# Two transformer blocks: stick-breaking attention, MLP, chunked attention, pooling, gated FFN

A Trainium2 kernel in Tile, and a series of changes to it. Each change is traced through the code, then its result is given.

The kernel streams every weight matrix as a list of `Unit` objects; each is loaded by `nc.sync`, units 0 and 1 into `raw0` tiles and the others into a `raw` tile, and split into `hi` and `lo` parts by the scalar and vector engines (for unit `BF + 2`, scalar and GpSimd). TensorE multiplies these parts with activations that are split in the same way and accumulates mostly in the four `acc` banks of `psa`, while transposes, scores and broadcasts use the four `aux` banks of `psx`. Residual tiles `resT[n, t]` hold 128 tokens by 512 features, and most other intermediates share the 50 slots of the `ring` pool. One Python loop over the units fixes the order on each engine: at step `i` it runs deferred evacuations and tasks at places "A", "B" and "C", then the unit's products, then the tasks of place "E". Semaphores follow from tile accesses, and a tile takes its slot at its first write and gives it back after its last access.

## The inputs

The reference program's inputs, by name, type and shape:

~~~text
x: float32 [1, 256, 2048]
positions: int32 [1, 256]
norm_mix: float32 [1, 2048]
norm_mlp: float32 [1, 2048]
final_norm: float32 [2048]
sb_w_qkv: float32 [1, 2048, 6144]
sb_w_o: float32 [1, 2048, 2048]
hg_w_in: float32 [0, 2048, 8192]
hg_lb_logits: float32 [1, 2048]
hg_g_norm: float32 [0, 128]
hg_w_o: float32 [0, 2048, 2048]
mla_w_dkv: float32 [0, 2048, 1344]
mla_q_norm: float32 [0, 768]
mla_kv_norm: float32 [0, 512]
mla_w_uq: float32 [0, 768, 3072]
mla_w_ukv: float32 [0, 512, 4096]
mla_w_o: float32 [0, 2048, 2048]
mlp_w1: float32 [1, 2048, 8192]
mlp_w2: float32 [1, 8192, 2048]
pre_mix_g_2: float32 [1, 2048]
w_in_2: float32 [1, 2048, 4096]
rel_bias_2: float32 [1, 8, 257]
pool_w_2: float32 [1, 4, 256, 256]
pool_scale_2: float32 [1, 1024]
w_o_2: float32 [1, 2048, 2048]
post_mix_g_2: float32 [1, 2048]
pre_ffn_g_2: float32 [1, 2048]
w_up_2: float32 [1, 2048, 11264]
conv_w_2: float32 [1, 3, 11264]
conv_b_2: float32 [1, 11264]
w_down_2: float32 [1, 5632, 2048]
post_ffn_g_2: float32 [1, 2048]
~~~

## The kernel

This version passes the check below.

~~~python
from contextlib import ExitStack
import concourse.bass as bass
import concourse.tile as tile
from concourse import mybir
from concourse._compat import with_exitstack
from concourse.masks import make_identity
F32 = mybir.dt.float32
F32R = mybir.dt.float32r
AF = mybir.ActivationFunctionType
ALU = mybir.AluOpType
AX = mybir.AxisListType
P = 128
T = 256
D = 2048
KD = D // P
NC = D // 512
HEADS1 = 16
HEADS2 = 8
NQ = 4
F2 = 5632
FC = 4
FT = F2 // P // FC
FTILES = 2 * FC * FT
EPS = 1e-6
RING = 50
GROUP = 8
BLK = 128
CHUNK = 64
HALVES = (slice(0, 256), slice(256, 512))
class Unit:
    def __init__(self, src, blocks, width, mm, evac):
        self.src = src
        self.blocks = blocks
        self.width = width
        self.mm = mm
        self.evac = evac
        self.acc = None
        self.halves = []
    def w(self, j):
        for a, b, hi, lo in self.halves:
            if a <= j < b:
                s = slice((j - a) * self.width, (j - a + 1) * self.width)
                return hi[:, s], lo[:, s]
        raise IndexError(j)
@with_exitstack
def tile_two_blocks(ctx: ExitStack, tc: tile.TileContext, xT, x_tok, w_q_k, w_v, w_o, w1, w2,
                    w_q_k2, w_u2, w_v2, w_pool, w_o2, w_up, w_down,
                    g_mix, vecs, g_fin, g_post, g_post2, rel, out):
    nc = tc.nc
    V, A, G, PE = nc.vector, nc.scalar, nc.gpsimd, nc.tensor
    const = ctx.enter_context(tc.tile_pool(name="const", bufs=1))
    wp = ctx.enter_context(tc.tile_pool(name="wp", bufs=3))
    ring = ctx.enter_context(tc.tile_pool(name="ring", bufs=RING))
    tmp = ctx.enter_context(tc.tile_pool(name="tmp", bufs=1))
    psa = ctx.enter_context(tc.tile_pool(name="psa", bufs=4, space=bass.MemoryType.PSUM))
    psx = ctx.enter_context(tc.tile_pool(name="psx", bufs=4, space=bass.MemoryType.PSUM))
    def slot(dt, name):
        return ring.tile([P, 512], dt, tag="slot", name=name)
    def t256(name):
        return tmp.tile([P, T], F32, tag="t256", name=name, bufs=10)
    def t384(name):
        return tmp.tile([P, 384], F32, tag="t384", name=name, bufs=6)
    def small(name):
        return tmp.tile([P, 8], F32, tag="small", name=name, bufs=10)
    def rbt(name):
        return tmp.tile([P, T], F32, tag="rb", name=name, bufs=2)
    def aux(name):
        return psx.tile([P, 512], F32, tag="aux", name=name)
    def accum(name):
        return psa.tile([P, 512], F32, tag="acc", name=name)
    units = []
    tasks = {}
    queue = {}
    late = {}
    hurried = set()
    clock = [0]
    st = {}
    def at(step, place, fn):
        tasks.setdefault((step, place), []).append(fn)
    def run(step, place):
        for fn in tasks.pop((step, place), []):
            fn()
    def later(n, fn):
        if st.get("now"):
            fn()
        else:
            queue.setdefault(clock[0] + n, []).append(fn)
    def hold(first, n, step=None, place="A"):
        for k in range(first, first + n):
            late[k] = (first + n if step is None else step, place)
    def hi_copy(dst, src, scale=1.0):
        A.activation(out=dst[:, 0:T], in_=src, func=AF.Copy, scale=scale)
    def lo_copy(dst, src):
        V.tensor_tensor(out=dst[:, T:2 * T], in0=src, in1=dst[:, 0:T].bitcast(F32), op=ALU.subtract)
    def lo_scaled(dst, src, g):
        V.scalar_tensor_tensor(out=dst[:, T:2 * T], in0=src, scalar=g,
                               in1=dst[:, 0:T].bitcast(F32), op0=ALU.mult, op1=ALU.subtract)
    def load(i):
        u = units[i]
        n = u.blocks * u.width
        u.raw = wp.tile([P, 2048], F32, tag="raw", name=f"raw{i}", bufs=3)
        nc.sync.dma_start(out=u.raw[:, 0:n], in_=u.src)
    def halves(i):
        u = units[i]
        b0 = (u.blocks + 1) // 2
        for a, b in ((0, b0), (b0, u.blocks)):
            hi = wp.tile([P, 1024], F32R, tag="hi", name=f"hi{i}_", bufs=6)
            lo = wp.tile([P, 1024], F32R, tag="lo", name=f"lo{i}_", bufs=6)
            u.halves.append((a, b, hi, lo))
            yield a * u.width, b * u.width, hi, lo
    def split(i, eng=V):
        raw = units[i].raw
        for a, b, hi, lo in halves(i):
            hi, lo = hi[:, 0:b - a], lo[:, 0:b - a]
            A.activation(out=hi, in_=raw[:, a:b], func=AF.Copy)
            yield lambda a=a, b=b, hi=hi, lo=lo: eng.tensor_tensor(
                out=lo, in0=raw[:, a:b], in1=hi.bitcast(F32), op=ALU.subtract)
    def block(u, j, op, first, last):
        hi, lo = u.w(j)
        if last:
            PE.matmul(u.acc[:, 0:T], lhsT=lo, rhs=op[:, 0:T], start=False, stop=False)
            PE.matmul(u.acc, lhsT=hi, rhs=op, start=False, stop=True)
        else:
            PE.matmul(u.acc, lhsT=hi, rhs=op, start=first, stop=False)
            PE.matmul(u.acc[:, 0:T], lhsT=lo, rhs=op[:, 0:T], start=False, stop=False)
    def features(u, ops, order=None, part=None):
        order = range(u.blocks) if order is None else order
        a, b = part or (0, len(order))
        n = len(order)
        if a == 0:
            u.acc = accum("acc")
        def lead(k):
            PE.matmul(u.acc, lhsT=u.w(order[k])[0], rhs=ops[order[k]], start=k == 0, stop=k == n - 1)
        def rest(k):
            PE.matmul(u.acc[:, 0:T], lhsT=u.w(order[k])[1], rhs=ops[order[k]][:, 0:T], start=False, stop=False)
        for g in range(a, b, GROUP):
            some = range(g, min(g + GROUP, b))
            for f in ((rest, lead) if b == n and some[-1] == n - 1 and g else (lead, rest)):
                for k in some:
                    f(k)
    def pair(i, ops, order, tail, mid=None, end=None):
        u, v = units[i], units[i + 1]
        n = len(order)
        features(u, ops, order, (0, n - tail))
        if mid:
            mid()
        features(v, ops, order, (0, n - tail))
        features(u, ops, order, (n - tail, n))
        features(v, ops, order, (n - tail, n))
        if end:
            end()
    def keep_warm(n):
        ps = aux("ps_warm")
        for _ in range(n):
            PE.matmul(ps[:, 0:P], lhsT=ones, rhs=ones, start=True, stop=True)
    def nothing(u):
        pass
    def tokens(some, accs, first, last, one_by_one):
        wide = [slice(0, 512)]
        todo = [(n, k, t, c) for n, (u, _) in enumerate(some) for k in range(u.blocks)
                for t in range(2) for c in (HALVES if len(accs) > 2 and t else wide)]
        if one_by_one:
            todo.sort(key=lambda x: (x[2], x[3].start))
        for n, k, t, c in todo:
            u, ops = some[n]
            hi, lo = u.w(k)
            xh = ops[k][:, t * P:(t + 1) * P]
            xl = ops[k][:, T + t * P:T + (t + 1) * P]
            acc = accs[2][:, c] if c.start else accs[t][:, c]
            PE.matmul(acc, lhsT=xh, rhs=hi[:, c], start=first and n == k == 0, stop=False)
            PE.matmul(acc, lhsT=xh, rhs=lo[:, c], start=False, stop=False)
            PE.matmul(acc, lhsT=xl, rhs=hi[:, c], start=False,
                      stop=last and n == len(some) - 1 and k == u.blocks - 1)
    def token_units(srcs, ops, evac, apart=0):
        accs = []
        at_k = 0
        i0, n = len(units), len(srcs)
        def mine(j, at_k):
            u = units[i0 + j]
            return u, [ops[at_k + k] for k in range(u.blocks)]
        for j, (src, nk) in enumerate(srcs):
            def mm(u, j=j, at_k=at_k):
                if j == 0:
                    accs.extend(accum("acc") for _ in range(3 if apart else 2))
                if j < n - apart:
                    tokens([mine(j, at_k)], accs, j == 0, j == n - 1, False)
                elif j == n - apart:
                    ks = [at_k + sum(x[1] for x in srcs[j:m]) for m in range(j, n)]
                    tokens([mine(j + m, k) for m, k in enumerate(ks)], accs, j == 0, True, True)
            def ev(u, j=j):
                if j == n - 1:
                    evac(accs)
            units.append(Unit(src, nk, 512, mm, ev))
            at_k += nk
    def whole(u):
        t = t256("half")
        A.activation(out=t, in_=u.acc[:, T:2 * T], func=AF.Copy)
        return t
    def squares(src, col):
        junk = slot(F32, "junk")[:, 0:src.shape[-1]]
        A.activation(out=junk, in_=src, func=AF.Square, accum_out=col)
    def root(src, dst):
        A.activation(out=dst, in_=src, func=AF.Ln, scale=1.0 / D, bias=eps)
        A.activation(out=dst, in_=dst, func=AF.Exp, scale=-0.5)
    def diag(col):
        dg = t256("diag")
        for t in range(2):
            V.tensor_scalar(out=dg[:, t * P:(t + 1) * P], in0=ident, scalar1=col[:, t:t + 1],
                            scalar2=None, op0=ALU.mult)
        return dg
    def spread(name):
        st[name] = rbt(name)
        ps = aux("ps_rb")
        PE.matmul(ps[:, 0:T], lhsT=ones, rhs=st[name + "_d"], start=True, stop=True)
        A.activation(out=st[name], in_=ps[:, 0:T], func=AF.Copy)
    def column_root(cols, dst):
        v = small("v")
        V.tensor_reduce(out=v[:, 0:1], in_=cols, axis=AX.X, op=ALU.add)
        root(v[:, 0:1], dst)
    def factor_of(c, rb, col):
        for t in range(2):
            column_root(c[:, 4 * t:4 * t + 4], c[:, 8 + t:9 + t])
        st[col] = c[:, 8:10]
        st[rb + "_d"] = diag(st[col])
    def columns(name):
        st[name] = const.tile([P, 16], F32, name=name)
        return st[name]
    resT = {}
    turned = {}
    def turn(n):
        for b in range(2):
            ps = aux("ps_turn")
            for t in range(2):
                for c in range(2):
                    f = 2 * b + c
                    PE.transpose(ps[:, c * T + t * P:c * T + (t + 1) * P],
                                 resT[n, t][:, f * P:(f + 1) * P], ident)
            turned[n, b] = ps
    def operands(ops, n, gain, order=(0, 1, 2, 3)):
        for f in order:
            m = 4 * n + f
            ops[m] = slot(F32R, "a")
            src, g = turned[n, f // 2][:, (f % 2) * T:(f % 2 + 1) * T], gains[gain][:, m:m + 1]
            hi_copy(ops[m], src, g)
            lo_scaled(ops[m], src, g)
    xin = []
    res = []
    def res_of(m):
        return res[m // 2][:, (m % 2) * T:(m % 2 + 1) * T]
    qk = {}
    zz = {}
    A1 = {}
    o1 = {}
    V1 = {}
    def evac_scaled(store, h, part, r):
        def f(u):
            if part == 0:
                store[h] = slot(F32, "qk")
            t = whole(u)
            def by_factor():
                V.tensor_tensor(out=store[h][:, part * T:(part + 1) * T], in0=t, in1=st[r], op=ALU.mult)
            def g():
                V.tensor_tensor(out=t, in0=u.acc[:, 0:T], in1=t, op=ALU.add)
                if r in st:
                    by_factor()
                else:
                    unscaled.append(by_factor)
            later(1, g)
        return f
    unscaled = []
    def scale_some(n):
        for fn in unscaled[0:n]:
            fn()
        del unscaled[0:n]
    def mm_start(u):
        for k, v in enumerate(units[0:4]):
            v.acc = accum("acc") if k < 2 else aux("acc")
        for n in range(4):
            for v in units[0:4]:
                some = range(4 * n, 4 * n + 4)
                for k in some:
                    PE.matmul(v.acc, lhsT=v.w(k)[0], rhs=xin[k], start=k == 0, stop=False)
                for k in some:
                    PE.matmul(v.acc[:, 0:T], lhsT=v.w(k)[1], rhs=xin[k][:, 0:T], start=False, stop=k == KD - 1)
    def mm_spread(rb, ops):
        def f(u):
            features(u, ops, None, (0, KD // 2))
            spread(rb)
            features(u, ops, None, (KD // 2, KD))
        return f
    SPREAD1 = 7
    for h in range(HEADS1):
        for part in range(2):
            i = len(units)
            mm = (mm_start if i == 0 else nothing if i < 4 else
                  mm_spread("rb1", xin) if i == SPREAD1 else (lambda u: features(u, xin)))
            units.append(Unit(w_q_k[h, part], KD, BLK, mm, evac_scaled(qk, h, part, "rb1")))
    for k in range(4):
        hold(k, 1, 4 + k // 3, "ABC"[k % 3])
    for t in range(2):
        at(2 + t, "B", lambda t=t: load_tokens(t))
        for n in range(NC):
            at(5 + t, ("ABCC", "BBCC")[t][n], lambda n=n, t=t: squares(resT[n, t], st["c1"][:, 4 * t + n:4 * t + n + 1]))
    at(4, "B", lambda: load_vectors())
    at(9, "C", lambda: prepare())
    at(SPREAD1, "A", lambda: factor_of(st["c1"], "rb1", "col1"))
    for k in range(4):
        at(SPREAD1 + 1 + k // 3, "ABC"[k % 3], lambda: scale_some(2))
    def sb_scores(h):
        ps = aux("ps_z")
        q, k = qk[h][:, 0:T], qk[h][:, T:2 * T]
        PE.matmul(ps[:, 0:T], lhsT=k[:, 0:P], rhs=q, start=True, stop=True)
        PE.matmul(ps[:, T:T + P], lhsT=k[:, P:T], rhs=q[:, P:T], start=True, stop=True)
        zz[h] = ps
    def later_only(ap, fill):
        d = ap[:, 0:384].rearrange("p (b q) -> p b q", b=3)[:, 0:3:2, :]
        G.affine_select(out=d, in_=d, pattern=[[0, 2], [1, P]], compare_op=ALU.is_gt,
                        fill=fill, base=0, channel_multiplier=-1)
    scale = float(P) ** -0.5
    def sb_chain(h):
        z, e = t384("z"), t384("e")
        V.tensor_scalar(out=z, in0=zz[h][:, 0:384], scalar1=scale, scalar2=None, op0=ALU.mult)
        V.scalar_tensor_tensor(out=e, in0=z, scalar=-1.0, in1=z, op0=ALU.mult, op1=ALU.min)
        zz[h] = (z, e)
        def a():
            A.activation(out=e, in_=e, func=AF.Exp)
            A.activation(out=e, in_=e, func=AF.Ln, bias=1.0)
            later(1, b)
        def b():
            V.scalar_tensor_tensor(out=e, in0=z, scalar=0.0, in1=e, op0=ALU.max, op1=ALU.add)
            later_only(e, 0.0)
            later(1, c)
        def c():
            hi, lo = slot(F32R, "sp_hi"), slot(F32R, "sp_lo")
            A.activation(out=hi[:, 0:384], in_=e, func=AF.Copy)
            zz[h] = (z, e, hi, lo)
            later(1, d)
        def d():
            _, _, hi, lo = zz[h]
            V.tensor_tensor(out=lo[:, 0:384], in0=e, in1=hi[:, 0:384].bitcast(F32), op=ALU.subtract)
        later(1, a)
    def sb_sums(h):
        z, sp, hi, lo = zz[h]
        ps = aux("ps_s")
        PE.matmul(ps[:, 0:384], lhsT=tri, rhs=hi[:, 0:384], start=True, stop=False)
        PE.matmul(ps[:, 0:384], lhsT=tri, rhs=lo[:, 0:384], start=False, stop=False)
        PE.matmul(ps[:, P:T], lhsT=ones, rhs=sp[:, T:384], start=False, stop=True)
        zz[h] = (z, ps)
    def sb_chain_c(h):
        z, ps = zz.pop(h)
        a = slot(F32, "A1")
        V.tensor_tensor(out=z, in0=z, in1=ps[:, 0:384], op=ALU.subtract)
        later_only(z, -1e30)
        A1[h] = a
        later(1, lambda: A.activation(out=a[:, 0:384], in_=z, func=AF.Exp))
    for h in range(HEADS1):
        s = max(2 * h, SPREAD1 - 1 + 3 * h // 2)
        at(s + 2, "E", lambda h=h: sb_scores(h))
        at(s + 3, "A", lambda h=h: sb_chain(h))
        at(s + 4, "E", lambda h=h: sb_sums(h))
        at(s + 5, "A", lambda h=h: sb_chain_c(h))
    def evac_values(vt, c, col):
        def f(accs):
            vt[c] = []
            for t in range(2):
                v = slot(F32, "V")
                A.activation(out=v, in_=accs[t], func=AF.Copy, scale=st[col][:, t:t + 1])
                vt[c].append(v)
        return f
    def attend(h, probs, vt, o):
        c, d = h // 4, (h % 4) * P
        ps = aux("ps_o")
        PE.matmul(ps[:, 0:T], lhsT=vt[c][0][:, d:d + P], rhs=probs[h][:, 0:T], start=True, stop=False)
        PE.matmul(ps[:, P:T], lhsT=vt[c][1][:, d:d + P], rhs=probs[h][:, T:384], start=False, stop=True)
        o[h] = ps
    def attend_out(h, o):
        t, ps = slot(F32R, "o"), o[h]
        hi_copy(t, ps[:, 0:T])
        later(1, lambda: lo_copy(t, ps[:, 0:T]))
        o[h] = t
    BV1 = len(units)
    for c in range(4):
        token_units([(w_v[c, j], 4) for j in range(4)], xin, evac_values(V1, c, "col1"))
    for c in range(3):
        for j in range(4):
            s = BV1 + 4 * c + 4 + j
            at(s, "E", lambda h=4 * c + j: attend(h, A1, V1, o1))
            at(s + 1, "A", lambda h=4 * c + j: attend_out(h, o1))
    a2 = {}
    a4 = {}
    def evac_residual(n, then=None):
        def f(accs):
            for t in range(2):
                V.tensor_tensor(out=resT[n, t], in0=accs[t], in1=resT[n, t], op=ALU.add)
            if then:
                later(1, lambda: then(n))
        return f
    def squares2(n):
        for t in range(2):
            squares(resT[n, t], st["c2"][:, 4 * t + n:4 * t + n + 1])
    BO1 = len(units)
    at(BO1, "A", lambda: columns("c2"))
    for j in range(4):
        at(BO1 + j // 2, "E", lambda h=12 + j: attend(h, A1, V1, o1))
        at(BO1 + j // 2 + 1, "A", lambda h=12 + j: attend_out(h, o1))
    for n in range(NC):
        token_units([(w_o[n, j], 4) for j in range(4)], o1, evac_residual(n, squares2))
        if n < NC - 1:
            at(len(units), "E", lambda n=n: turn(n))
            at(len(units) + 1, "A", lambda n=n: operands(a2, n, "mlp"))
    def last_turn(ops, gain, then):
        def f():
            turn(NC - 1)
            operands(ops, NC - 1, gain)
            then()
        return f
    hid = {}
    def evac_hidden(f):
        def g(u):
            t, w = whole(u), t256("sq_relu")
            def h():
                V.tensor_tensor(out=t, in0=u.acc[:, 0:T], in1=t, op=ALU.add)
                V.scalar_tensor_tensor(out=t, in0=t, scalar=0.0, in1=st["rb2"], op0=ALU.max, op1=ALU.mult)
                later(1, square)
            def square():
                A.activation(out=w, in_=t, func=AF.Square)
                hid[f] = slot(F32R, "hid")
                hi_copy(hid[f], w)
                later(1, lambda: lo_copy(hid[f], w))
            later(1, h)
        return g
    def pairs(first, ops, n, tail, mid=None, end=None):
        def f(m):
            if m == 0:
                return lambda u: pair(first, ops, list(range(n)), tail, mid, end)
            if m == 1:
                return nothing
            return lambda u: features(u, ops)
        hold(first, 2)
        hurried.add(first - 1)
        return f
    def last_sums(n):
        for t in range(2):
            r, w, i = resT[n, t], slot(F32, "w"), 4 * t + n
            st["normed", n, t] = w
            squares(r, st["c3"][:, i:i + 1])
            V.tensor_tensor(out=w, in0=r, in1=bc[n], op=ALU.mult)
            squares(w, st["c4"][:, i:i + 1])
    bc = []
    def broadcast(src):
        bc.clear()
        for n in range(NC):
            t = slot(F32, "gain")
            nc.gpsimd.dma_start(out=t, in_=src[:, n * 512:(n + 1) * 512])
            bc.append(t)
    for q in range(NQ):
        last = q == NQ - 1
        if q == 0:
            mm = pairs(len(units), a2, KD, 4, last_turn(a2, "mlp", lambda: factor_of(st["c2"], "rb2", "col2")),
                       lambda: spread("rb2"))
        else:
            mm = lambda f: (lambda u: features(u, a2))
        for f in range(KD):
            units.append(Unit(w1[q, f], KD, BLK, mm(f), evac_hidden(f)))
        if last:
            at(len(units), "A", lambda: (broadcast(g_fin), columns("c3"), columns("c4")))
        for n in range(NC):
            token_units([(w2[q, n, j], 4) for j in range(4)], hid, evac_residual(n, last_sums if last else None))
            if last and n < NC - 1:
                at(len(units), "E", lambda n=n: turn(n))
                at(len(units) + 1, "A", lambda n=n: operands(a4, n, "both"))
    B2 = len(units)
    def factor34():
        c, s, w = small("col34"), small("s4"), small("w4")
        for t in range(2):
            column_root(st["c3"][:, 4 * t:4 * t + 4], c[:, t:t + 1])
            V.tensor_reduce(out=s[:, t:t + 1], in_=st["c4"][:, 4 * t:4 * t + 4], axis=AX.X, op=ALU.add)
        st["col3"], st["col34"] = c, c[:, 4:6]
        V.tensor_tensor(out=c[:, 2:4], in0=c[:, 0:2], in1=c[:, 0:2], op=ALU.mult)
        V.tensor_tensor(out=w[:, 0:2], in0=s[:, 0:2], in1=c[:, 2:4], op=ALU.mult)
        root(w[:, 0:2], w[:, 2:4])
        V.tensor_tensor(out=c[:, 4:6], in0=c[:, 0:2], in1=w[:, 2:4], op=ALU.mult)
        st["rb34_d"] = diag(c[:, 4:6])
    def normed(n):
        for t in range(2):
            resT[n, t] = st.pop(("normed", n, t))
            A.activation(out=resT[n, t], in_=resT[n, t], func=AF.Copy, scale=st["col3"][:, t:t + 1])
    for n in range(NC):
        at(B2 + 4 + 2 * n, "B", lambda n=n: normed(n))
    qk2 = {}
    ss = {}
    P2 = {}
    o2 = {}
    V2 = {}
    mm = pairs(len(units), a4, KD, 4, last_turn(a4, "both", factor34), lambda: spread("rb34"))
    for h in range(HEADS2):
        for part in range(2):
            units.append(Unit(w_q_k2[h, part], KD, BLK, mm(2 * h + part), evac_scaled(qk2, h, part, "rb34")))
    def ca_scores(h):
        ps = aux("ps_s2")
        q, k = qk2[h][:, 0:T], qk2[h][:, T:2 * T]
        PE.matmul(ps[:, 0:P], lhsT=q[:, 0:P], rhs=k[:, 0:P], start=True, stop=True)
        PE.matmul(ps[:, P:384], lhsT=q[:, P:T], rhs=k, start=True, stop=True)
        b = tmp.tile([P, 384], F32, tag="bias", name="bias", bufs=2)
        nc.sync.dma_start(out=b, in_=rel[h])
        G.memset(b[0:CHUNK, CHUNK:P], -1e30)
        G.memset(b[0:CHUNK, P + 3 * CHUNK:384], -1e30)
        ss[h] = (ps, b)
    tiles = ((0, P), (P, 384))
    def ca_chain(h):
        ps, b = ss[h]
        s, c = t384("s"), small("mx")
        ss[h] = s
        V.scalar_tensor_tensor(out=s, in0=ps[:, 0:384], scalar=scale, in1=b, op0=ALU.mult, op1=ALU.add)
        for n, (x0, x1) in enumerate(tiles):
            V.tensor_reduce(out=c[:, n:n + 1], in_=s[:, x0:x1], axis=AX.X, op=ALU.max, negate=True)
        def e():
            for n, (x0, x1) in enumerate(tiles):
                A.activation(out=s[:, x0:x1], in_=s[:, x0:x1], func=AF.Exp, bias=c[:, n:n + 1],
                             accum_out=c[:, 2 + n:3 + n])
            later(1, f)
        def f():
            V.reciprocal(out=c[:, 4:6], in_=c[:, 2:4])
            for n, (x0, x1) in enumerate(tiles):
                V.tensor_scalar(out=s[:, x0:x1], in0=s[:, x0:x1], scalar1=c[:, 4 + n:5 + n],
                                scalar2=None, op0=ALU.mult)
        later(1, e)
    def ca_turn(h):
        s = ss[h]
        ps = aux("ps_pt")
        for n in range(3):
            PE.transpose(ps[:, n * P:(n + 1) * P], s[:, n * P:(n + 1) * P], ident)
        ss[h] = ps
    def ca_keep(h):
        p = slot(F32, "P2")
        A.activation(out=p[:, 0:384], in_=ss.pop(h)[:, 0:384], func=AF.Copy)
        P2[h] = p
    for h in range(HEADS2):
        s = B2 + max(2 * h, 1)
        at(s + 2, "E", lambda h=h: ca_scores(h))
        at(s + 3, "A", lambda h=h: ca_chain(h))
        at(s + 4, "E", lambda h=h: ca_turn(h))
        at(s + 5, "A", lambda h=h: ca_keep(h))
    BU = len(units)
    pooled = {}
    def counts():
        st["inv"] = []
        for n in range(2):
            iv = slot(F32, "inv")
            for k in range(2):
                w = 2 << (2 * n + k)
                V.memset(iv[:, k * T:(k + 1) * T], 1.0 / w)
                V.tensor_scalar(out=pos[:, 16:32], in0=pos[:, 0:16], scalar1=float(w), scalar2=None, op0=ALU.min)
                V.reciprocal(out=iv[:, k * T:k * T + 16], in_=pos[:, 16:32])
            st["inv"].append(iv)
    at(BU, "C", counts)
    def padded(name):
        return tmp.tile([P, 16 + T], F32, tag="pad", name=name, bufs=3)
    def evac_u(m):
        def f(u):
            g = m // 2
            t, x = whole(u), padded("u")
            G.memset(x[:, 0:16], 0.0)
            def sums():
                V.tensor_tensor(out=t, in0=u.acc[:, 0:T], in1=t, op=ALU.add)
                V.tensor_tensor(out=x[:, 16:16 + T], in0=t, in1=st["rb34"], op=ALU.mult)
                y = padded("y")
                G.tensor_tensor(out=y[:, 2:272], in0=x[:, 2:272], in1=x[:, 1:271], op=ALU.add)
                for k in range(1, g + 1):
                    w, sh = padded("w"), 1 << k
                    G.tensor_tensor(out=w[:, 2 * sh:272], in0=y[:, 2 * sh:272], in1=y[:, sh:272 - sh], op=ALU.add)
                    y = w
                mean = t256("mean")
                G.tensor_tensor(out=mean, in0=y[:, 16:272],
                                in1=st["inv"][g // 2][:, (g % 2) * T:(g % 2 + 1) * T], op=ALU.mult)
                G.tensor_tensor(out=mean, in0=mean, in1=x[:, 16:272], op=ALU.subtract)
                pooled[m] = slot(F32R, "pooled")
                def keep():
                    hi_copy(pooled[m], mean)
                    later(1, lambda: lo_copy(pooled[m], mean))
                later(3, keep)
            later(1, sums)
        return f
    for m in range(8):
        units.append(Unit(w_u2[m], KD, BLK, lambda u: features(u, a4), evac_u(m)))
    BV2 = len(units)
    token_units([(w_v2[0, j], 4) for j in range(4)], a4, evac_values(V2, 0, "col34"))
    def mm_pool(u):
        for g in range(4):
            ps = aux("ps_pool")
            for dt in range(2):
                half = ps[:, dt * T:(dt + 1) * T]
                for kt in range(2):
                    hi, lo = u.w(g * 4 + kt * 2 + dt)
                    op = pooled[2 * g + kt]
                    PE.matmul(half, lhsT=hi, rhs=op[:, 0:T], start=kt == 0, stop=False)
                    PE.matmul(half, lhsT=hi, rhs=op[:, T:2 * T], start=False, stop=False)
                    PE.matmul(half, lhsT=lo, rhs=op[:, 0:T], start=False, stop=kt == 1)
            for dt in range(2):
                m = 2 * g + dt
                half, by = ps[:, dt * T:(dt + 1) * T], gains["pool"][:, m:m + 1]
                o2[8 + m] = slot(F32R, "p")
                hi_copy(o2[8 + m], half, by)
                lo_scaled(o2[8 + m], half, by)
    units.append(Unit(w_pool, 16, BLK, mm_pool, nothing))
    token_units([(w_v2[1, j], 4) for j in range(4)], a4, evac_values(V2, 1, "col34"))
    BO2 = len(units)
    for h in range(8):
        s = BV2 + 4 + h if h < 4 else BO2
        at(s, "E", lambda h=h: attend(h, P2, V2, o2))
        at(s + 1, "A", lambda h=h: attend_out(h, o2))
    class Ordered:
        def __getitem__(self, k):
            return o2[(k + 8) % 16]
    mg = {}
    def evac_o2(n):
        def f(accs):
            if n == 0:
                st["c5"] = const.tile([P, 16], F32, name="c5")
            c = st["c5"]
            for t in range(2):
                mg[n, t] = slot(F32, "m")
                parts = [accs[1][:, HALVES[0]], accs[-1][:, HALVES[1]]]
                if n < NC - 1 or t == 0:
                    squares(accs[t], c[:, 4 * t + n:4 * t + n + 1])
                else:
                    for x, part in enumerate(parts):
                        squares(part, c[:, 7 + x:8 + x])
                if n == NC - 1:
                    column_root(c[:, 4 * t:4 + 5 * t], c[:, 9 + t:10 + t])
                if n == NC - 1 and t == 1:
                    join(2, 0)
                if n < NC - 1 or t == 0:
                    V.tensor_tensor(out=mg[n, t], in0=accs[t], in1=bc[n], op=ALU.mult)
                if n == NC - 1 and t == 0:
                    join(0, 0)
                    join(1, 0)
            st["last_m"] = parts
        return f
    def join(n, t):
        r = resT[n, t]
        V.scalar_tensor_tensor(out=r, in0=mg[n, t], scalar=st["c5"][:, 9 + t:10 + t], in1=r,
                               op0=ALU.mult, op1=ALU.add)
    at(BO2, "A", lambda: broadcast(g_post))
    for n in range(NC):
        token_units([(w_o2[n, j], 4) for j in range(4)], Ordered(), evac_o2(n), 1 if n == NC - 1 else 0)
    BF = len(units)
    a6 = {}
    def mm_first(u):
        three = units[BF:BF + 3]
        parts = split(BF + 2, G)
        c6 = columns("c6")
        def operands6(n):
            operands(a6, n, "ffn", (0, 2, 1, 3))
        def products(n, some):
            for k in (0, 2, 1, 3):
                for v in some:
                    block(v, 4 * n + k, a6[4 * n + k], n == k == 0, n == k == 3)
        for v in three:
            v.acc = accum("acc")
        two, third = three[0:2], three[2:3]
        keep_warm(9)
        join(0, 1)
        turn(0)
        join(1, 1)
        operands6(0)
        turn(1)
        next(parts)()
        products(0, two)
        join(2, 1)
        operands6(1)
        turn(2)
        next(parts)()
        products(1, two)
        for part, half in zip(st["last_m"], HALVES):
            V.tensor_tensor(out=mg[NC - 1, 1][:, half], in0=part, in1=bc[NC - 1][:, half], op=ALU.mult)
        join(3, 0)
        join(3, 1)
        products(0, third)
        operands6(2)
        turn(3)
        products(2, two)
        products(1, third)
        operands6(3)
        products(3, two[0:1])
        products(3, two[1:2])
        products(2, third)
        products(3, third)
        def squares6(n):
            for t in range(2):
                squares(resT[n, t], c6[:, 4 * t + n:4 * t + n + 1])
        for n in range(NC):
            at(BF + 1, "ABCC"[n], lambda n=n: squares6(n))
        at(BF + 2, "A", lambda: factor_of(c6, "rb6", "col6"))
    ff = {}
    gate = {}
    K_TANH = 0.7978845608028654
    def conv(u, n, then):
        t, c = whole(u), t256("c")
        def f():
            V.tensor_tensor(out=t, in0=u.acc[:, 0:T], in1=t, op=ALU.add)
            V.tensor_tensor(out=t, in0=t, in1=st["rb6"], op=ALU.mult)
            later(1, g)
        def g():
            A.activation(out=c, in_=t, func=AF.Identity, bias=cw[:, 4 * n + 3:4 * n + 4],
                         scale=cw[:, 4 * n + 2:4 * n + 3])
            later(1, h)
        def h():
            V.scalar_tensor_tensor(out=c[:, 1:T], in0=t[:, 0:T - 1], scalar=cw[:, 4 * n + 1:4 * n + 2],
                                   in1=c[:, 1:T], op0=ALU.mult, op1=ALU.add)
            V.scalar_tensor_tensor(out=c[:, 2:T], in0=t[:, 0:T - 2], scalar=cw[:, 4 * n:4 * n + 1],
                                   in1=c[:, 2:T], op0=ALU.mult, op1=ALU.add)
            later(1, lambda: then(c))
        later(1, f)
    def evac_gate(n, f):
        def then(c):
            s = t256("s")
            A.activation(out=s, in_=c, func=AF.Square)
            def a():
                V.tensor_scalar(out=s, in0=s, scalar1=0.044715 * K_TANH, scalar2=K_TANH, op0=ALU.mult, op1=ALU.add)
                G.tensor_tensor(out=s, in0=s, in1=c, op=ALU.mult)
                later(1, b)
            def b():
                A.activation(out=s, in_=s, func=AF.Tanh)
                later(1, d)
            def d():
                gate[f] = t256("gate")
                V.scalar_tensor_tensor(out=gate[f], in0=s, scalar=1.0, in1=c, op0=ALU.add, op1=ALU.mult)
            later(1, a)
        return lambda u: conv(u, n, then)
    def evac_up(n, f):
        def then(c):
            G.tensor_tensor(out=c, in0=gate.pop(f), in1=c, op=ALU.mult)
            def keep():
                ff[f] = slot(F32R, "ff")
                hi_copy(ff[f], c)
                later(1, lambda: lo_copy(ff[f], c))
            later(1, keep)
        return lambda u: conv(u, n, then)
    ya = {}
    def evac_down(fc, n):
        def f(accs):
            last = fc == FC - 1
            if last and n == 0:
                st["c7"] = const.tile([P, 16], F32, name="c7")
            if last and n == NC - 1:
                return end(accs)
            for t in range(2):
                if fc == 0:
                    ya[n, t] = slot(F32, "y")
                    A.activation(out=ya[n, t], in_=accs[t], func=AF.Copy)
                    continue
                y = ya[n, t]
                V.tensor_tensor(out=y, in0=accs[t], in1=y, op=ALU.add)
                if last:
                    c = st["c7"]
                    later(1, lambda y=y, t=t: squares(y, c[:, 4 * t + n:4 * t + n + 1]))
                    later(2, lambda y=y: V.tensor_tensor(out=y, in0=y, in1=bc[n], op=ALU.mult))
        return f
    def end(accs):
        c = st["c7"]
        n = NC - 1
        sq = [[c[:, 3:4]], [c[:, 7:8], c[:, 8:9]]]
        factor, known, dg = [c[:, 9:10], c[:, 10:11]], c[:, 11:14], t256("diag")[:, 0:P]
        def more(x, src, dst):
            V.tensor_scalar(out=dst, in0=src, scalar1=1.0 / D, scalar2=known[:, x:x + 1], op0=ALU.mult, op1=ALU.add)
        def raise_to(t, src, x):
            A.activation(out=factor[t], in_=src, func=AF.Ln, scale=1.0 / D, bias=known[:, x:x + 1])
            A.activation(out=factor[t], in_=factor[t], func=AF.Exp, scale=-0.5)
        def add(t, part, acc, col):
            y = ya[n, t][:, part]
            V.tensor_tensor(out=y, in0=acc[:, part], in1=y, op=ALU.add)
            squares(y, col)
        def result(m, t):
            y = ya[m, t]
            V.scalar_tensor_tensor(out=y, in0=y, scalar=factor[t], in1=resT[m, t], op0=ALU.mult, op1=ALU.add)
            store(nc.sync, y, m, t)
        def store(queue, y, m, t):
            queue.dma_start(out=out[t * P:(t + 1) * P, m * 512:(m + 1) * 512], in_=y)
        def gained(t):
            V.tensor_tensor(out=ya[n, t], in0=ya[n, t], in1=bc[n], op=ALU.mult)
        for t in range(2):
            V.tensor_reduce(out=known[:, t:t + 1], in_=c[:, 4 * t:4 * t + 3], axis=AX.X, op=ALU.add)
        V.tensor_scalar(out=known[:, 0:2], in0=known[:, 0:2], scalar1=1.0 / D, scalar2=EPS, op0=ALU.mult, op1=ALU.add)
        add(0, slice(0, 512), accs[0], sq[0][0])
        raise_to(0, sq[0][0], 0)
        gained(0)
        add(1, HALVES[0], accs[1], sq[1][0])
        for m in (1, 2, 3):
            result(m, 0)
        more(1, sq[1][0], known[:, 2:3])
        ps = aux("ps_end")
        PE.matmul(ps, lhsT=ident, rhs=resT[0, 1], start=True, stop=False)
        add(1, HALVES[1], accs[2], sq[1][1])
        result(0, 0)
        raise_to(1, sq[1][1], 2)
        gained(1)
        keep_warm(7)
        V.tensor_scalar(out=dg, in0=ident, scalar1=factor[1], scalar2=None, op0=ALU.mult)
        PE.matmul(ps, lhsT=dg, rhs=ya[0, 1], start=False, stop=True)
        y = slot(F32, "y_end")
        A.activation(out=y, in_=ps, func=AF.Copy)
        store(nc.scalar, y, 0, 1)
        for m in (1, 2, 3):
            result(m, 1)
    nth = 0
    for fc in range(FC):
        for f in range(FT):
            for part in range(2):
                n = part * FC * FT + fc * FT + f
                mm = (mm_first if nth == 0 else nothing if nth < 3 else
                      mm_spread("rb6", a6) if nth == 3 else (lambda u: features(u, a6)))
                units.append(Unit(w_up[n], KD, BLK, mm, (evac_up if part else evac_gate)(n, f)))
                nth += 1
        if fc == FC - 1:
            at(len(units), "A", lambda: broadcast(g_post2))
            at(len(units) + 6, "A", lambda: A.preload_act_table_set("natural_log_exp_and_others"))
        for n in range(NC):
            w = w_down[fc, n]
            token_units([(w[:, a * 512:min(a + 4, FT) * 512], min(4, FT - a)) for a in range(0, FT, 4)],
                        ff, evac_down(fc, n), 2 if fc == FC - 1 and n == NC - 1 else 0)
    for n in range(4):
        hold(BF + n, 1, BF + 3 + n % 2, "C")
    gains = {}
    with tc.manual_schedule():
        g1 = const.tile([P, KD], F32, name="g1")
        A.dma_start(out=g1, in_=g_mix)
        for n in range(KD // 2):
            res.append(slot(F32, "res"))
        early = [[slot(F32, "raw0") for n in range(4)] for i in range(2)]
        for i in range(2, 5):
            units[i].raw = wp.tile([P, 2048], F32, tag="raw", name=f"raw{i}", bufs=3)
        ones = const.tile([P, P], F32, name="ones")
        V.memset(ones, 1.0)
        keep_warm(9)
        A.preload_act_table_set("natural_log_exp_and_others")
        def first_raw(i, n):
            return early[i][n] if i < 2 else units[i].raw[:, n * 512:(n + 1) * 512]
        for n in range(4):
            for m in range(4):
                if m < 2:
                    x = 2 * n + m
                    nc.sync.dma_start(out=res[x], in_=xT[:, x * 512:(x + 1) * 512])
                nc.sync.dma_start(out=first_raw(m, n), in_=units[m].src[:, n * 512:(n + 1) * 512])
        nc.sync.dma_start(out=units[4].raw, in_=units[4].src)
        columns("c1")
        vec = const.tile([P, 4 * KD + 8 + 4 * FTILES], F32, name="vec")
        for n, nm in enumerate(("mlp", "fin", "pre", "ffn")):
            gains[nm] = vec[:, n * KD:(n + 1) * KD]
        gains["mix"], gains["pool"] = g1, vec[:, 4 * KD:4 * KD + 8]
        cw = vec[:, 4 * KD + 8:4 * KD + 8 + 4 * FTILES]
        ident = const.tile([P, P], F32, name="ident")
        tri = const.tile([P, P], F32R, name="tri")
        tri32 = slot(F32, "tri32")[:, 0:P]
        eps = const.tile([P, 1], F32, name="eps")
        pos = const.tile([P, 32], F32, name="pos")
        posi = const.tile([P, 16], mybir.dt.int32, name="posi")
        both = const.tile([P, KD], F32, name="both")
        make_identity(nc, ident)
        G.memset(eps, EPS)
        G.affine_select(out=tri32, in_=ones, pattern=[[-1, P]], compare_op=ALU.is_ge, fill=0.0,
                        base=0, channel_multiplier=1)
        V.tensor_copy(out=tri, in_=tri32)
        G.iota(posi, pattern=[[1, 16]], base=1, channel_multiplier=0)
        for i in range(3):
            list(halves(i))
        for n in range(4):
            units[3].halves.append((4 * n, 4 * n + 4, slot(F32R, "hi3"), slot(F32R, "lo3")))
        def first_split(i, n):
            part = slice(0, 512) if i == 3 else slice((n % 2) * 512, (n % 2 + 1) * 512)
            _, _, hi, lo = units[i].halves[n if i == 3 else n // 2]
            A.activation(out=hi[:, part], in_=first_raw(i, n), func=AF.Copy)
            V.tensor_tensor(out=lo[:, part], in0=first_raw(i, n), in1=hi[:, part].bitcast(F32), op=ALU.subtract)
        for n in range(4):
            for k in range(4 * n, 4 * n + 4):
                x = slot(F32R, "xin")
                hi_copy(x, res_of(k), g1[:, k:k + 1])
                lo_scaled(x, res_of(k), g1[:, k:k + 1])
                xin.append(x)
                for i in ((0,), (), (), (1, 2, 3))[k % 4]:
                    first_split(i, n)
        gains["both"] = both
        def load_tokens(t):
            for n in range(NC):
                resT[n, t] = slot(F32, "resT")
                nc.sync.dma_start(out=resT[n, t], in_=x_tok[t * P:(t + 1) * P, n * 512:(n + 1) * 512])
        def load_vectors():
            nc.sync.dma_start(out=vec, in_=vecs)
        def prepare():
            up = cw[:, 2 * FTILES:4 * FTILES]
            V.tensor_scalar(out=up, in0=up, scalar1=0.5, scalar2=None, op0=ALU.mult)
            V.tensor_copy(out=pos[:, 0:16], in_=posi)
            V.tensor_tensor(out=both, in0=gains["fin"], in1=gains["pre"], op=ALU.mult)
        n = len(units)
        rest = None
        for i, u in enumerate(units):
            parts = iter(()) if i < 2 or i + 2 >= n or i + 2 == BF + 2 else split(i + 2)
            for p, place in enumerate("ABC"):
                clock[0] = 100 + 3 * i + p
                if rest:
                    rest()
                for fn in queue.pop(clock[0], []):
                    fn()
                for k in range(max(0, i - 4), i):
                    if late.get(k, (k + 1, "A")) == (i, place):
                        st["now"] = k in hurried
                        units[k].evac(units[k])
                        st["now"] = False
                run(i, place)
                if p == 0 and 1 < i < n - 3:
                    load(i + 3)
                rest = next(parts, None)
            u.mm(u)
            run(i, "E")
        units[n - 1].evac(units[n - 1])
def _blocks(w, kt, nt):
    return w.reshape(kt, P, nt, P).transpose(2, 1, 0, 3)
def _rows(w, kt, nc):
    return w.reshape(4, kt // 4, P, nc, 512).transpose(3, 0, 2, 1, 4)
def _gain(g):
    return g.reshape(-1, P).T
def kernel(**inputs):
    import numpy as np
    import concourse.bacc as bacc
    from concourse.bass_utils import run_bass_kernel_spmd as launch
    a = {k: np.asarray(v) for k, v in inputs.items()}
    x = a["x"][0]
    wq = a["sb_w_qkv"][0]
    wi = a["w_in_2"][0]
    aw = D // 2
    w2 = a["mlp_w2"][0].reshape(NQ, D, D)
    wo2 = a["w_o_2"][0]
    rb = a["rel_bias_2"][0]
    conv = np.concatenate([a["conv_w_2"][0], a["conv_b_2"][0][None]], 0)
    conv = conv.reshape(4, FTILES, P).transpose(2, 1, 0).reshape(P, -1)
    q, k = np.arange(P)[:, None], np.arange(T)[None, :]
    far = np.clip(np.concatenate([q - k[:, 0:P], q + P - k], 1), -128, 128) + 128
    arrays = {
        "xT": x.T.reshape(KD, P, T).transpose(1, 0, 2),
        "x_tok": x,
        "w_q_k": np.stack([_blocks(wq[:, 0:D], KD, 16), _blocks(wq[:, D:2 * D], KD, 16)], 1),
        "w_v": _rows(wq[:, 2 * D:], KD, 4),
        "w_o": _rows(a["sb_w_o"][0], KD, NC),
        "w1": _blocks(a["mlp_w1"][0], KD, 64).reshape(NQ, KD, P, KD, P),
        "w2": np.stack([_rows(w2[q], KD, NC) for q in range(NQ)]),
        "w_q_k2": np.stack([_blocks(wi[:, 0:aw], KD, 8), _blocks(wi[:, aw:2 * aw], KD, 8)], 1),
        "w_u2": _blocks(wi[:, 3 * aw:], KD, 8),
        "w_v2": _rows(wi[:, 2 * aw:3 * aw], KD, 2),
        "w_pool": a["pool_w_2"][0].reshape(4, 2, P, 256).transpose(2, 0, 1, 3),
        "w_o2": _rows(np.concatenate([wo2[aw:], wo2[:aw]], 0), KD, NC),
        "w_up": _blocks(a["w_up_2"][0], KD, FTILES),
        "w_down": a["w_down_2"][0].reshape(FC, FT, P, NC, 512).transpose(0, 3, 2, 1, 4),
        "g_mix": _gain(a["norm_mix"][0]),
        "vecs": np.concatenate([_gain(a["norm_mlp"][0]), _gain(a["final_norm"]), _gain(a["pre_mix_g_2"][0]),
                                _gain(a["pre_ffn_g_2"][0]), _gain(a["pool_scale_2"].reshape(-1)), conv], 1),
        "g_fin": np.broadcast_to(a["final_norm"], (P, D)),
        "g_post": np.broadcast_to(a["post_mix_g_2"][0], (P, D)),
        "g_post2": np.broadcast_to(a["post_ffn_g_2"][0], (P, D)),
        "rel": rb[:, far],
    }
    flat = {"xT": 0, "w_q_k": 2, "w_v": 2, "w_o": 2, "w1": 2, "w2": 3, "w_q_k2": 2, "w_u2": 1, "w_v2": 2,
            "w_pool": 0, "w_o2": 2, "w_up": 1, "w_down": 2}
    for name, lead in flat.items():
        w = arrays[name]
        arrays[name] = w.reshape(*w.shape[:lead], P, -1)
    arrays = {"in_" + k: np.ascontiguousarray(v) for k, v in arrays.items()}
    nc = bacc.Bacc("TRN2", target_bir_lowering=False, num_devices=1)
    args = [nc.dram_tensor(k, v.shape, mybir.dt.from_np(v.dtype), kind="ExternalInput").ap()
            for k, v in arrays.items()]
    out = nc.dram_tensor("out", (T, D), F32, kind="ExternalOutput").ap()
    with tile.TileContext(nc) as tc:
        tile_two_blocks(tc, *args, out)
    r = launch(nc, [arrays], core_ids=[0])
    return r.results[0]["out"].reshape(1, T, D)
~~~

## The check

Each version is built for the chip and then run in the instruction-level simulator with its race detector on. The run must end, and the outputs must be finite and agree with the reference within bounds. A version can fail by a data race (a PSUM bank conflict among them), a semaphore race, a deadlock, NaN or inf, wrong values, a read of memory that it has not written, or a refusal by the build. The simulator fills memory that was never written with NaN and refuses most reads of bytes that still belong to an earlier tile. Tile gives a tile its slot at its first write; tiles of one tag take their slots in the order in which the code first writes them, while other ready work may be reordered; a deadlock over slots is found when the kernel is built.

## Change 1, to the kernel above

~~~diff
--- before.py
+++ after.py
@@ -628,8 +628,6 @@
                         squares(part, c[:, 7 + x:8 + x])
                 if n == NC - 1:
                     column_root(c[:, 4 * t:4 + 5 * t], c[:, 9 + t:10 + t])
-                if n == NC - 1 and t == 1:
-                    join(2, 0)
                 if n < NC - 1 or t == 0:
                     V.tensor_tensor(out=mg[n, t], in0=accs[t], in1=bc[n], op=ALU.mult)
                 if n == NC - 1 and t == 0:
@@ -637,9 +635,9 @@
                     join(1, 0)
             st["last_m"] = parts
         return f
-    def join(n, t):
-        r = resT[n, t]
-        V.scalar_tensor_tensor(out=r, in0=mg[n, t], scalar=st["c5"][:, 9 + t:10 + t], in1=r,
+    def join(n, t, part=slice(0, 512)):
+        r = resT[n, t][:, part]
+        V.scalar_tensor_tensor(out=r, in0=mg[n, t][:, part], scalar=st["c5"][:, 9 + t:10 + t], in1=r,
                                op0=ALU.mult, op1=ALU.add)
     at(BO2, "A", lambda: broadcast(g_post))
     for n in range(NC):
@@ -652,21 +650,40 @@
         c6 = columns("c6")
         def operands6(n):
             operands(a6, n, "ffn", (0, 2, 1, 3))
-        def products(n, some):
-            for k in (0, 2, 1, 3):
+        def products(n, some, ks=(0, 2, 1, 3)):
+            for k in ks:
+                m = 4 * n + k
                 for v in some:
-                    block(v, 4 * n + k, a6[4 * n + k], n == k == 0, n == k == 3)
+                    PE.matmul(v.acc, lhsT=v.w(m)[0], rhs=a6[m], start=m == 0, stop=False)
+                for v in some:
+                    PE.matmul(v.acc[:, 0:T], lhsT=v.w(m)[1], rhs=a6[m][:, 0:T], start=False, stop=m == KD - 1)
+        def turn_one(n, b, t):
+            if (n, b) not in turned_now:
+                turned_now[n, b] = turned[n, b] = aux("ps_turn")
+            ps = turned[n, b]
+            for c in range(2):
+                f = 2 * b + c
+                PE.transpose(ps[:, c * T + t * P:c * T + (t + 1) * P], resT[n, t][:, f * P:(f + 1) * P], ident)
+        turned_now = {}
         for v in three:
             v.acc = accum("acc")
         two, third = three[0:2], three[2:3]
-        keep_warm(9)
-        join(0, 1)
-        turn(0)
+        for n in range(2):
+            for b in range(2):
+                turn_one(n, b, 0)
+        keep_warm(4)
+        for b, half in enumerate(HALVES):
+            join(0, 1, half)
+            turn_one(0, b, 1)
+        join(2, 0)
+        operands(a6, 0, "ffn", (0, 2))
         join(1, 1)
-        operands6(0)
-        turn(1)
+        operands(a6, 0, "ffn", (1, 3))
+        products(0, two, (0, 2))
+        for b in range(2):
+            turn_one(1, b, 1)
         next(parts)()
-        products(0, two)
+        products(0, two, (1, 3))
         join(2, 1)
         operands6(1)
         turn(2)
~~~

The change starts the transposes of `resT[0, 0]` and `resT[1, 0]` before a shortened `keep_warm`, splits `join(0, 1)` and the first products of `mm_first` into smaller steps, and moves `join(2, 0)` there from `evac_o2`. Two things are to be checked: whether `resT[2, 0]` is joined before `turn(2)` reads it, and whether the four `aux` slots can serve every `ps_turn` and `ps_warm` tile in program order.

In `mm_first`, `join(2, 0)` stands after the two half joins of `resT[0, 1]`. Its operand `mg[2, 0]` comes from `evac_o2` for block 2, and its factor from `column_root` in the `t == 0` pass of block 3. `turn(2)` stands further down, after `operands6(1)`, so `resT[2, 0]` is joined once and in time.

The new loop calls `turn_one(n, b, 0)` four times, and each first write takes one of the four `aux` slots. All four tiles still await `turn_one(n, b, 1)` and the reads in `operands`. `keep_warm(4)` then needs a fifth slot.

The order on PE is fixed as written under `tc.manual_schedule()`, so the transposes of `turn_one(0, b, 1)` stay behind the warm products. `operands(a6, 0, ...)` waits for those transposes, and its reads are the first to release a slot, for which the warm products wait. The circle is closed. The copies of `split(BF + 2, G)` stand behind `operands` on the scalar queue, so that unit's `raw` slot stays held too, and the load of unit `BF + 5` stalls.

Verdict: it deadlocks.

Result: the version deadlocked.

~~~text
DeadlockException: Deadlock detected!
Tile raw246_12051 (needed by I-12052, InstDMACopy from kernel.py::102) is waiting for a slot of tag 'raw' of pool 'wp' (bufs=3); all of that tag's slots are held by raw243_11737, raw244_11802, raw245_12018.
Tile ps_warm_11820 (needed by I-11821, InstMatmult from kernel.py::155) is waiting for a slot of tag 'aux' of pool 'psx' (bufs=4); all of that tag's slots are held by ps_turn_11808, ps_turn_11811, ps_turn_11814, ps_turn_11817.
If the tiles on a line above must be live at the same time, raise bufs= for their tag or give some of them another tag.
  line 988, in kernel: with tile.TileContext(nc) as tc:
~~~

## Change 2, to the kernel above

~~~diff
--- before.py
+++ after.py
@@ -273,15 +273,17 @@
             fn()
         del unscaled[0:n]
     def mm_start(u):
-        for k, v in enumerate(units[0:4]):
-            v.acc = accum("acc") if k < 2 else aux("acc")
-        for n in range(4):
-            for v in units[0:4]:
-                some = range(4 * n, 4 * n + 4)
-                for k in some:
-                    PE.matmul(v.acc, lhsT=v.w(k)[0], rhs=xin[k], start=k == 0, stop=False)
-                for k in some:
-                    PE.matmul(v.acc[:, 0:T], lhsT=v.w(k)[1], rhs=xin[k][:, 0:T], start=False, stop=k == KD - 1)
+        for v in units[0:3]:
+            v.acc = accum("acc") if v is not units[2] else aux("acc")
+        for n in range(5):
+            if n < 4:
+                for v in units[0:3]:
+                    for k in range(4 * n, 4 * n + 4):
+                        PE.matmul(v.acc, lhsT=v.w(k)[0], rhs=xin[k], start=k == 0, stop=False)
+            if n > 0:
+                for v in units[0:3]:
+                    for k in range(4 * n - 4, 4 * n):
+                        PE.matmul(v.acc[:, 0:T], lhsT=v.w(k)[1], rhs=xin[k][:, 0:T], start=False, stop=k == KD - 1)
     def mm_spread(rb, ops):
         def f(u):
             features(u, ops, None, (0, KD // 2))
@@ -292,11 +294,11 @@
     for h in range(HEADS1):
         for part in range(2):
             i = len(units)
-            mm = (mm_start if i == 0 else nothing if i < 4 else
+            mm = (mm_start if i == 0 else nothing if i < 3 else
                   mm_spread("rb1", xin) if i == SPREAD1 else (lambda u: features(u, xin)))
             units.append(Unit(w_q_k[h, part], KD, BLK, mm, evac_scaled(qk, h, part, "rb1")))
-    for k in range(4):
-        hold(k, 1, 4 + k // 3, "ABC"[k % 3])
+    hold(0, 1, 2, "A")
+    hold(1, 1, 2, "B")
     for t in range(2):
         at(2 + t, "B", lambda t=t: load_tokens(t))
         for n in range(NC):
~~~

The change leaves unit 3 out of `mm_start`, runs the `lo` products one group behind the `hi` products, and evacuates units 0 to 2 earlier. Two things are to be checked: whether `ring` can keep the `hi3` and `lo3` tiles until unit 3's own `features` reads them, and whether each evacuation of units 0 to 2 follows the last product into its accumulator.

Before the loop the ring holds 8 `res`, 8 `raw0`, 1 `tri32`, 8 `hi3` and `lo3`, and 16 `xin` tiles, 41 of 50 slots. `load_tokens` adds 4 at step 2 and 4 at step 3, which makes 49 with nothing released. The next first write is `junk` at step 5; a `qk` tile is first written by `by_factor`, which waits in `unscaled` until `scale_some` runs from step 8 on. Unit 3's `features` stands at step 3, so nothing needs its slots earlier, and its four entries `(4 * n, 4 * n + 4, ...)` cover all 16 blocks.

`mm_start` runs wholly at step 0. Per unit it issues 16 `hi` products, the first with `start`, over 512 columns, and each group's `lo` products follow its `hi` products. At `n == 4` only `lo` products for `k` 12 to 15 remain. Units 0 and 1 are evacuated at step 2, and unit 2 by the default `(k + 1, "A")` at step 3, behind every product. Seven entries reach `unscaled`, and four calls of `scale_some(2)` cover eight.

Verdict: it passes the check.

Result: the version passed the check.

## Change 3, to the kernel above

~~~diff
--- before.py
+++ after.py
@@ -628,8 +628,6 @@
                         squares(part, c[:, 7 + x:8 + x])
                 if n == NC - 1:
                     column_root(c[:, 4 * t:4 + 5 * t], c[:, 9 + t:10 + t])
-                if n == NC - 1 and t == 1:
-                    join(2, 0)
                 if n < NC - 1 or t == 0:
                     V.tensor_tensor(out=mg[n, t], in0=accs[t], in1=bc[n], op=ALU.mult)
                 if n == NC - 1 and t == 0:
@@ -637,9 +635,9 @@
                     join(1, 0)
             st["last_m"] = parts
         return f
-    def join(n, t):
-        r = resT[n, t]
-        V.scalar_tensor_tensor(out=r, in0=mg[n, t], scalar=st["c5"][:, 9 + t:10 + t], in1=r,
+    def join(n, t, part=slice(0, 512)):
+        r = resT[n, t][:, part]
+        V.scalar_tensor_tensor(out=r, in0=mg[n, t][:, part], scalar=st["c5"][:, 9 + t:10 + t], in1=r,
                                op0=ALU.mult, op1=ALU.add)
     at(BO2, "A", lambda: broadcast(g_post))
     for n in range(NC):
@@ -652,21 +650,38 @@
         c6 = columns("c6")
         def operands6(n):
             operands(a6, n, "ffn", (0, 2, 1, 3))
-        def products(n, some):
-            for k in (0, 2, 1, 3):
+        def products(n, some, ks=(0, 2, 1, 3)):
+            for k in ks:
+                m = 4 * n + k
                 for v in some:
-                    block(v, 4 * n + k, a6[4 * n + k], n == k == 0, n == k == 3)
+                    PE.matmul(v.acc, lhsT=v.w(m)[0], rhs=a6[m], start=m == 0, stop=False)
+                for v in some:
+                    PE.matmul(v.acc[:, 0:T], lhsT=v.w(m)[1], rhs=a6[m][:, 0:T], start=False, stop=m == KD - 1)
+        def turn_one(n, b, t):
+            if (n, b) not in turned_now:
+                turned_now[n, b] = turned[n, b] = aux("ps_turn")
+            ps = turned[n, b]
+            for c in range(2):
+                f = 2 * b + c
+                PE.transpose(ps[:, c * T + t * P:c * T + (t + 1) * P], resT[n, t][:, f * P:(f + 1) * P], ident)
+        turned_now = {}
         for v in three:
             v.acc = accum("acc")
         two, third = three[0:2], three[2:3]
-        keep_warm(9)
-        join(0, 1)
-        turn(0)
+        for b in range(2):
+            turn_one(0, b, 0)
+        keep_warm(6)
+        for b, half in enumerate(HALVES):
+            join(0, 1, half)
+            turn_one(0, b, 1)
+        join(2, 0)
+        operands(a6, 0, "ffn", (0, 2))
         join(1, 1)
-        operands6(0)
+        operands(a6, 0, "ffn", (1, 3))
+        products(0, two, (0, 2))
         turn(1)
         next(parts)()
-        products(0, two)
+        products(0, two, (1, 3))
         join(2, 1)
         operands6(1)
         turn(2)
~~~

The change transposes `resT[0, 0]` before a shorter `keep_warm`, joins and transposes `resT[0, 1]` by halves, reorders the first products, and moves `join(2, 0)` into `mm_first`. Two things are to be checked: whether the `aux` slots suffice while both `turned[0, b]` tiles stay open across `keep_warm`, and whether `resT[2, 0]` is joined exactly once before `turn(2)` reads it.

`turn_one(0, b, 0)` first writes two `ps_turn` tiles, and `keep_warm(6)` takes a third slot. Nothing reads `ps_warm`, so its slot is free after the sixth product, and `turn(1)` finds two slots while `turned[0, 0]` and `turned[0, 1]` are held. The two calls of `operands(a6, 0, ...)` stand before `turn(2)` and release its pair; `operands6(1)` does so for `turn(3)`. Before `turn_one(0, b, 1)` reads columns `256 * b` to `256 * b + 255` of `resT[0, 1]`, `join(0, 1, half)` has joined the same columns. Both token halves are therefore in each `turned[0, b]` before `operands` reads it.

`evac_o2` no longer calls `join(2, 0)`; the one call stands in `mm_first`, which follows the evacuation of unit `BF - 1` at step `BF`. That evacuation has written `st["c5"][:, 9:10]`, and block 2 wrote `mg[2, 0]`. `turn(2)` comes after `operands6(1)`, so it transposes a tile joined exactly once. The split products still start each accumulator at `m == 0` and visit every block once.

Verdict: it passes the check.

Result: the version passed the check.

## Change 4, on top of change 3

~~~diff
--- before.py
+++ after.py
@@ -668,9 +668,10 @@
         for v in three:
             v.acc = accum("acc")
         two, third = three[0:2], three[2:3]
-        for b in range(2):
-            turn_one(0, b, 0)
-        keep_warm(6)
+        for n in range(2):
+            for b in range(2):
+                turn_one(n, b, 0)
+        keep_warm(4)
         for b, half in enumerate(HALVES):
             join(0, 1, half)
             turn_one(0, b, 1)
~~~

The change adds `turn_one(1, b, 0)` for both `b` ahead of `keep_warm`, shortens `keep_warm` from 6 to 4 products, and keeps the later `turn(1)`. Two things are to be checked: whether `keep_warm` can obtain one of the four `aux` slots after four `ps_turn` tiles are first written, and whether `operands6(1)` reads `turned[1, b]` tiles that hold both token halves.

The new loop first writes four `ps_turn` tiles, for `(0, 0)`, `(0, 1)`, `(1, 0)` and `(1, 1)`, and fills the four `aux` slots. The tiles of `n == 1` receive two transposes each and are then never accessed: `turn(1)` calls `aux("ps_turn")` afresh and rebinds `turned[n, b] = ps` before any `operands` call for block 1. Their slots are thus released by transposes that stand ahead of `keep_warm(4)` on the same PE queue, and `ps_warm` takes one of them. No engine behind `keep_warm` has to act first.

`turn(1)` needs two slots. `turned[0, 0]` and `turned[0, 1]` hold two, while `ps_warm` and the other unread tile have been released by then. Its loops over `t` and `c` write columns 0 to 511 of each new tile. They read `resT[1, 0]`, joined in `evac_o2`, and `resT[1, 1]`, joined by `join(1, 1)` a few lines above. `operands6(1)` reads these new tiles, so both token halves are present; the early transposes of block 1 are only spare work.

Verdict: it passes the check.

Result: the version passed the check.

## Change 5, on top of change 3

~~~diff
--- before.py
+++ after.py
@@ -679,7 +679,8 @@
         join(1, 1)
         operands(a6, 0, "ffn", (1, 3))
         products(0, two, (0, 2))
-        turn(1)
+        for b in range(2):
+            turn_one(1, b, 1)
         next(parts)()
         products(0, two, (1, 3))
         join(2, 1)
~~~

The change replaces the call `turn(1)` in `mm_first` with `turn_one(1, b, 1)` for both values of `b`. Two things are to be checked: whether `resT[1, 1]` is joined before these transposes read it, and whether every column of `turned[1, 0]` and `turned[1, 1]` that `operands6(1)` reads has been written.

`join(1, 1)` stands before `operands(a6, 0, "ffn", (1, 3))` and `products(0, two, (0, 2))`, and the new loop follows them. The transposes of `turn_one(1, b, 1)` therefore read a joined `resT[1, 1]`.

In `mm_first` only block 0 passes through `turn_one` with `t == 0`, so `(1, b)` is not in `turned_now` and each call opens a fresh `aux` tile. It writes `ps[:, c * T + t * P:c * T + (t + 1) * P]` with `t` equal to 1, which is columns 128 to 255 and 384 to 511. No transpose of `resT[1, 0]` writes columns 0 to 127 or 256 to 383.

`operands6(1)` starts with `f == 0`, and its `hi_copy` reads `turned[1, 0][:, 0:256]`, of which the first 128 columns were never written by this tile. The `aux` slots have earlier owners: `attend` for heads 4 to 7 put four `ps_o` tiles there at `BO2`, each written over columns 0 to 255. The read meets bytes of an earlier tile; on a chip they would enter `a6` as tokens 0 to 127.

Verdict: it reads memory that it has not written, or goes out of bounds.

Result: the version read memory that it had not written, or went out of bounds.

~~~text
RuntimeError: Attempt to read data for psum tensor ps_turn_11849 (id: 284) accessed memory that's potentially conflicting with
  - ps_o_11178 (line 68, id: 270)
~~~

## Change 6, to the kernel above

~~~diff
--- before.py
+++ after.py
@@ -894,7 +894,7 @@
         n = len(units)
         rest = None
         for i, u in enumerate(units):
-            parts = iter(()) if i < 2 or i + 2 >= n or i + 2 == BF + 2 else split(i + 2)
+            parts = iter(()) if i == 0 or i + 2 >= n or i + 2 == BF + 2 else split(i + 2)
             for p, place in enumerate("ABC"):
                 clock[0] = 100 + 3 * i + p
                 if rest:
@@ -907,7 +907,7 @@
                         units[k].evac(units[k])
                         st["now"] = False
                 run(i, place)
-                if p == 0 and 1 < i < n - 3:
+                if p == 0 and 0 < i < n - 3:
                     load(i + 3)
                 rest = next(parts, None)
             u.mm(u)
~~~

The change starts the main loop's `split(i + 2)` and `load(i + 3)` at step 1, so `split(3)` and `load(4)` also run there after the preamble's own handling of units 3 and 4. Two things are to be checked: whether `w` still returns correct, filled halves for unit 3, and whether the additional `raw`, `hi` and `lo` tiles obtain slots without a circular wait.

`mm_start` runs at step 0 and reads unit 3 through the preamble's four entries `(4 * n, 4 * n + 4, ...)`, which cover blocks 0 to 15. `split(3)` runs at step 1 and appends `(0, 8, ...)` and `(8, 16, ...)` behind them. `w` returns the first match, and unit 3's own `mm` is `nothing`, so its products use filled halves and the new ones are never multiplied.

`split(3)` needs two `hi` and two `lo` tiles beyond the six of each that units 0 to 2 hold; `mm_start`, already issued, is the last reader of those six. `load(4)` is a fourth `raw` tile for three slots, and unit 2's is released by the preamble's `first_split(2, n)`, which waits only for work issued before the loop. `load(4)` also rebinds `units[4].raw` before `split(4)` starts at step 2, so the preamble's copy is unread and is released after its transfer. `load(5)` can take that slot or unit 3's, which `split(3)` finishes reading within step 1. Every wait points to earlier work.

Verdict: it passes the check.

Result: the version passed the check.
